# A change to a kernel

A Trainium2 kernel in raw Bass. Each change is traced through the code before it is run; then its result is given, and at the end why.

## The inputs

From the reference program:

~~~python
D_MODEL = 2048
BATCH = 1
SEQ = 256
DEPTH = 2
DEC_BATCH = 8
DEC_SEQ = 8
PAST_LEN = 2048
PAGE_SIZE = 128
W_GLA = 3 * D_MODEL // 8
W_LRU = 3 * D_MODEL // 8
W_RET = D_MODEL - W_GLA - W_LRU
H_GLA = 4
DV_GLA = W_GLA // H_GLA
DK_GLA = DV_GLA // 2
GLA_RANK = 16
GLA_TAU = 16.0
H_LRU = 8
BLK_LRU = W_LRU // H_LRU
LRU_CONV = 4
LRU_C = 8.0
H_RET = 4
DK_RET = W_RET // H_RET
DV_RET = W_RET // H_RET
ROPE_BASE = 10000.0
D_FF = 5632
FFN_CONV = 3
CHUNK = 64
EPS = 1e-6
IN_SIZES = (H_GLA * DK_GLA, H_GLA * DK_GLA, W_GLA, GLA_RANK, W_GLA, W_LRU, W_LRU, W_RET, W_RET, W_RET, W_RET)
N_IN = sum(IN_SIZES)
kernel_name = "hymba_gla_rglru_retention_convffn_step"
~~~

The reference program's inputs, by name, type and shape:

~~~text
x_prompt: float32 [1, 256, 2048]
x_sample: float32 [8, 8, 2048]
state_gla: float32 [2, 8, 4, 96, 192]
state_ret: float32 [2, 8, 4, 128, 128]
state_lru: float32 [2, 8, 768]
state_lru_conv: float32 [2, 8, 3, 768]
state_ffn_conv: float32 [2, 8, 2, 11264]
c_prompt: float32 [1, 2048]
c_sample: float32 [8, 2048]
norm1_g: float32 [2, 2048]
norm2_g: float32 [2, 2048]
final_g: float32 [2048]
w_ada: float32 [2, 2048, 12288]
b_ada: float32 [2, 12288]
w_in: float32 [2, 2048, 5904]
gla_w_alpha: float32 [2, 16, 384]
gla_b_alpha: float32 [2, 384]
gla_norm_g: float32 [2, 768]
lru_conv_w: float32 [2, 4, 768]
lru_conv_b: float32 [2, 768]
lru_w_a: float32 [2, 8, 96, 96]
lru_b_a: float32 [2, 768]
lru_w_x: float32 [2, 8, 96, 96]
lru_b_x: float32 [2, 768]
lru_lambda: float32 [2, 768]
ret_norm_g: float32 [2, 512]
w_out: float32 [2, 2048, 2048]
ffn_w_up: float32 [2, 2048, 11264]
ffn_conv_w: float32 [2, 3, 11264]
ffn_conv_b: float32 [2, 11264]
ffn_w_down: float32 [2, 5632, 2048]
~~~

## The kernel

This version passes the check below. Parts that the changes do not touch are left out, as marked.

~~~python
import concourse.bass as bass
from concourse import mybir
from concourse.alu_op_type import AluOpType as ALU
from contextlib import ExitStack
import math
D = 2048
DEPTH = 2
SEQ = 256
NS, TS = 8, 8
T = SEQ + NS * TS
W3 = 768
WR = 512
# ... lines 13 to 18 left out
P = 128
KC = D // P
NB_FF = 2 * D_FF // P
EPS = 1e-6
QSCALE = DK ** -0.5
SP = slice(0, SEQ)
# ... lines 25 to 36 stand in the diff
G_OUT = 200
G_UP, G_DOWN = [], []
_g = G_OUT + 64
# ... lines 40 to 45 left out
C_N1, C_N2, C_BADA = 0, 16, 32
C_GN, C_CW, C_CB, C_BA, C_BX, C_LAM, C_RN, C_FG, C_AL = 128, 134, 158, 164, 170, 176, 182, 186, 202
C_FF = 256
SH1, SC1, GA1, SH2, SC2, GA2 = (16 * i for i in range(6))
LEVELS = (64, 32, 16, 8, 4, 2, 1, 0)
def gla_segments(h):
    if h % 2 == 0:
        return [(h // 2 * 3, 0, 128, 0), (h // 2 * 3 + 1, 0, 64, 128)]
# ... lines 54 to 60 stand in the diff
        lay += [f"kvs{h}_{i}" for i in range(4)]
    lay += ["hs"] + [f"bc{j}" for j in range(6)]
    lay += ["lcv", "lco0", "lco1"] + [f"gate{g}_{j}" for j in range(6) for g in range(2)] + ["lho0", "lho1"]
    lay += [f"rvt{t}" for t in range(3)]
# ... lines 65 to 70 stand in the diff
    for part, names in enumerate((pro, lay, epi)):
        for i, name in enumerate(names):
            b = i % 4
# ... lines 74 to 83 stand in the diff
        spot = [base]
        def at(name, shape, dt, offset):
            return nc.alloc_sbuf_tensor_at(name, shape, dt, offset=offset)
# ... lines 87 to 94 left out
        m_at = spot[0]
        MH = new("MH", [P, KC, T], f32r)
        ML = new("ML", [P, KC, T], f32r)
        RAW = new("RAW", [P, 4, 4, 256], f32)
# ... lines 99 to 103 left out
        PAR = new("PAR", [P, 608], f32)
        MOD = new("MOD", [P, 96, 9], f32)
        CACT = new("CACT", [P, KC, 9], f32)
# ... lines 107 to 118 left out
        SEL = CST[0:64, 296:304]
        BLK = T * 4
        STG = at("STG", [P, 7, 128], f32, z_at)
# ... lines 122 to 127 stand in the diff
        DE = at("DE", [DK, H, T], f32, m_at + 14336)
        QP = at("QP", [DK, 2, T], f32, m_at + 19456)
        KP = at("KP", [DK, 2, T], f32, m_at + 22016)
        LA2 = at("LA2", [DK, H, T], f32, m_at + 19456)
# ... lines 132 to 170 left out
        OUTF = at("OUTF", [18, 2, 512], f32, z_at + 12 * BLK)
        YO = at("YO", [P, 3, D], f32, m_at)
        PS = ctx.enter_context(nc.psum_tensor("PS", [P, 8, 512], f32))
        def sem(name):
# ... lines 175 to 180 stand in the diff
        pair_free = [sem("pair_free0"), sem("pair_free1")]
        job_done = sem("job_done")
        bank_free = [sem(f"bank_free{i}") for i in range(4)]
# ... lines 184 to 264 left out
        def bank(name):
            return PS[:, 4 + JOB[name][2], :]
        def freed(name):
# ... lines 268 to 282 stand in the diff
            Q_DOWN.append(q + 2 * n)
            q += 2 * n + 8
        assert q == PANELS
# ... lines 286 to 288 left out
        w_ada, w_in, w_out = rows2(I["w_ada"]), rows2(I["w_in"]), rows2(I["w_out"])
        w_up, w_down = rows2(I["ffn_w_up"]), rows2(I["ffn_w_down"])
        @block.sync
        def _(sp):
            def load(s, src, width=256):
                sp.dma_start(RAW[:, s, :, 0:width], src).then_inc(raw_loaded[s], 16)
            def unit(l, m, s, src, width=256):
                sp.wait_ge(split_ready, l * GRANULES + 2 * m + 2)
                load(s, src, width)
            def block_of(w, row, col, width=256):
                return w[bass.ds(row, 512), bass.ds(col, width)].rearrange("(c p) n -> p c n", p=P)
            with sp.Fori(0, DEPTH) as l:
# ... lines 301 to 312 stand in the diff
                        unit(l, i * 4 + u, u, block_of(w_in, l * D + 512 * u, i * 192, 192), 192)
                n0 = 16
                for col, width in ((768, 256), (1024, 256), (1280, 256), (1552, 256), (1536, RANK)):
                    for u in range(4):
                        unit(l, n0 + u, u, block_of(w_in, l * D + 512 * u, col, width), width)
                    n0 += 4
                with sp.Fori(0, 16) as i:
# ... lines 320 to 326 stand in the diff
                first = 0
                for n, k in zip(PARTS, DOWN_K):
                    with sp.Fori(0, n) as i:
# ... lines 330 to 343 left out
        def _(pool):
# ... lines 345 to 354 left out
            with pool.Fori(0, DEPTH) as l:
# ... lines 356 to 409 left out
                pool.dma_start(SLC[:], I["state_lru_conv"].rearrange("l b k w -> (l b k) w")[bass.ds(l * 24, 24), :]).then_inc(lru_in, 16)
                pool.dma_start(SLH[:], I["state_lru"].rearrange("l b w -> (l b) w")[bass.ds(l * 8, 8), :]).then_inc(lru_in, 16)
                hold(lru_rows, l * 2 + 1)
                pool.dma_start(O["lconv_p"].rearrange("l b k w -> (l b k) w")[bass.ds(l * 3, 3), :], OLC[0:3, :]).then_inc(lru_out, 16)
                pool.dma_start(O["lconv_s"].rearrange("l b k w -> (l b k) w")[bass.ds(l * 24, 24), :], OLC[3:27, :]).then_inc(lru_out, 16)
                hold(lru_rows, l * 2 + 2)
                pool.dma_start(O["lru_p"].rearrange("l b w -> (l b) w")[bass.ds(l, 1), :], OLH[0:1, :]).then_inc(lru_out, 16)
                pool.dma_start(O["lru_s"].rearrange("l b w -> (l b) w")[bass.ds(l * 8, 8), :], OLH[1:9, :]).then_inc(lru_out, 16)
# ... lines 418 to 445 left out
        def _(act):
            A = nc.scalar.activation
            def drain():
                nc.scalar.drain()
            def signal(s, n=1):
                nc.scalar.drain().then_inc(s, n)
            def his(l, rounds, first, n=8):
                for g in range(first, first + n):
                    s, half, value = loaded(l, rounds, g)
                    if half == 0:
# ... lines 456 to 462 stand in the diff
                    src = src.rearrange("p (a b) -> p a b", a=out.shape[1])
                return A(out, src, func, **kw)
            def squares(l, n, src, ready, value):
                act.wait_ge(ready, value)
# ... lines 467 to 470 left out
            def hn_his(l, n):
                with act.Fori(0, KC // 2) as i:
                    act.wait_ge(hn_f32, l * 32 + 16 * n + i * 2 + 2)
                    for j in range(2):
                        A(HH[:, bass.ds(i * 2 + j, 1)], TMP[:, j:j + 1], ACT.Copy).then_inc(hn_hi, 1)
            act.wait_ge(job_done, job_value("c", 0))
            A(CACT[:], bank("c")[:, 0:144].rearrange("p (k s) -> p k s", k=KC), ACT.Silu).then_inc(freed("c"), 1)
# ... lines 478 to 483 stand in the diff
                    for j in range(2):
                        his(l, i * 2 + j, LOOK)
                        act.wait_ge(split_used, panel_used(l, i * 16 + 8 * j + 8))
                        A(Z[0:DK, bass.ds(i * 4 + 2 * j, 2), :], PS[0:DK, 2 * j:2 * j + 2, 0:T], ACT.Copy).then_inc(pair_free[j], 1)
                for j in range(4):
                    his(l, 0, G_V + 8 * j + LOOK)
                    act.wait_ge(split_used, panel_used(l, G_V + 8 * j + 8))
                    pr = j % 2
                    A(Z[:, 8 + 2 * j:10 + 2 * j, :], PS[:, 2 * pr:2 * pr + 2, 0:T], ACT.Copy).then_inc(pair_free[pr], 1)
                his(l, 0, G_GLR + LOOK)
                take("glr", l, TMP[0:RANK, 0, :], (0, T), slice(0, RANK)).then_inc(freed("glr"), 1)
                signal(glr_ready)
                with act.Fori(0, 8) as i:
                    for j in range(2):
                        his(l, i * 2 + j, G_REST + LOOK)
                        act.wait_ge(split_used, panel_used(l, i * 16 + G_REST + 8 * j + 8))
                        A(Z[:, bass.ds(i * 4 + (16 + 2 * j), 2), :], PS[:, 2 * j:2 * j + 2, 0:T], ACT.Copy).then_inc(pair_free[j], 1)
# ... lines 501 to 510 left out
                for t, (_, n) in enumerate(tiles):
                    take(f"vt{t}_0", l, VTM[0:n, t, 0:512], (0, 512), slice(0, n)).then_inc(freed(f"vt{t}_0"), 1)
                    take(f"vt{t}_1", l, VTM[0:n, t, 512:768], (0, 256), slice(0, n)).then_inc(freed(f"vt{t}_1"), 1)
                signal(v_ready)
                for h in range(H):
                    for k in range(7):
                        n = T if LEVELS[k] <= 4 else SEQ
                        act.wait_ge(diff_ready, l * 32 + (8 * h + k + 1))
# ... lines 519 to 524 stand in the diff
                    A(EB[:, h % 2, 0:2], BC[:, h, 127:256:128], ACT.Exp)
                    A(EB[:, h % 2, 2:10], BC[:, h, 263:320:8], ACT.Exp)
                    signal(decay_ready)
                    take(f"kt{h}", l, KTM[:, 0:2, :], (0, 192))
                    take(f"kt{h}", l, KTM[0:64, 2, :], (192, 288), slice(0, 64)).then_inc(freed(f"kt{h}"), 1)
                    signal(ktm_ready)
                    take(f"kv{h}_0", l, ST[:, 8, :], (0, DV), slice(0, DK)).then_inc(freed(f"kv{h}_0"), 1)
                    signal(s1_ready)
                    for i, (tile, r0, n, _) in enumerate(gla_segments(h)):
                        take(f"o{h}_{i}", l, Z[r0:r0 + n, 8 + tile, :], (0, T), slice(r0, r0 + n)).then_inc(freed(f"o{h}_{i}"), 1)
                drain()
                A(Z[:, 0:6, :], Z[:, 8:14, :], ACT.Square).then_inc(osq_ready, 1)
                A(Z[:, 14:20, :], Z[:, 14:20, :], ACT.Silu).then_inc(gates_ready, 1)
                act.wait_ge(hms_ready, l * 2 + 1)
                A(TMP[0:H, 1, :], TMP[0:H, 1, :], ACT.Sqrt).then_inc(hrms_ready, 1)
                act.wait_ge(mix_f32, l * 3 + 1)
                A(MH[:, 0:6, :], Z[:, 8:14, :], ACT.Copy).then_inc(mix_hi, 1)
                drain()
                A(XE[:, :, 3:259], Z[:, 20:26, SP], ACT.Copy)
                A(XE[:, :, 259:347].rearrange("p j (b k) -> p j b k", k=11)[:, :, :, 3:11],
                  Z[:, 20:26, SS].rearrange("p j (b k) -> p j b k", k=TS), ACT.Copy)
                signal(xe_ready)
# ... lines 547 to 551 left out
                take("lco0", l, OLC[:, 0:512], (0, 512), slice(0, 27)).then_inc(freed("lco0"), 1)
                take("lco1", l, OLC[:, 512:768], (0, 256), slice(0, 27)).then_inc(freed("lco1"), 1)
                signal(lru_rows)
                for j in range(6):
                    for g, (dst, c) in enumerate(((GR, C_BA), (GI, C_BX))):
                        take(f"gate{g}_{j}", l, dst[:, j, :], (0, T), func=ACT.Sigmoid,
                             bias=PAR[:, c + j:c + j + 1]).then_inc(freed(f"gate{g}_{j}"), 1)
# ... lines 559 to 566 left out
                take("lho0", l, OLH[:, 0:512], (0, 512), slice(0, 9)).then_inc(freed("lho0"), 1)
                take("lho1", l, OLH[:, 512:768], (0, 256), slice(0, 9)).then_inc(freed("lho1"), 1)
# ... lines 569 to 571 left out
                A(MH[:, 6:12, :], GR[:], ACT.Copy).then_inc(mix_hi, 1)
# ... lines 573 to 579 left out
                for t, (_, n) in enumerate(tiles):
                    take(f"rvt{t}", l, RVT[0:n, t, :], (0, 512), slice(0, n)).then_inc(freed(f"rvt{t}"), 1)
                signal(v_ready)
                act.wait_ge(rtab_in, l * 80 + 80)
                for h in range(H):
                    take(f"rkt{h}", l, RKT[:, 0:2, :], (0, 256), scale=KD[:, 0, h:h + 1])
                    take(f"rkt{h}", l, RKT[0:64, 2, :], (256, 384), slice(0, 64),
                         scale=KD[0:64, 1, h:h + 1]).then_inc(freed(f"rkt{h}"), 1)
                    signal(ktm_ready)
                    take(f"rkv{h}_0", l, RST[:, 8, :], (0, DR)).then_inc(freed(f"rkv{h}_0"), 1)
                    signal(s1_ready)
                    take(f"ro{h}", l, Z[:, 40 + h, :], (0, T)).then_inc(freed(f"ro{h}"), 1)
                drain()
                A(Z[:, 36:40, :], Z[:, 40:44, :], ACT.Square).then_inc(osq_ready, 1)
                A(Z[:, 44:48, :], Z[:, 44:48, :], ACT.Silu).then_inc(gates_ready, 1)
                act.wait_ge(hms_ready, l * 2 + 2)
# ... lines 596 to 601 stand in the diff
                hn_his(l, 1)
                first = 0
                for p, (n, k) in enumerate(zip(PARTS, DOWN_K)):
                    with act.Fori(0, n) as i:
                        for side in range(2):
                            his(l, i * 2 + side, G_UP[p] + LOOK)
                            if side:
                                act.wait_ge(conv_done, l * 44 + i * 2 + (2 * first + 3))
                                A(YC[:, 0:2, 0:336], YC[:, 0:2, 0:336], ACT.Silu).then_inc(silu_done, 1)
                            act.wait_ge(split_used, panel_used(l, i * 16 + (G_UP[p] + 8 * side + 8)))
                            act.wait_ge(conv_done, l * 44 + i * 2 + (2 * first + side + 1))
                            A(EXT[:, 2 * side:2 * side + 2, 2:258], PS[:, 2 * side:2 * side + 2, SP], ACT.Copy)
                            A(EXT[:, 2 * side:2 * side + 2, 258:338].rearrange("p j (b k) -> p j b k", k=10)[:, :, :, 2:10],
                              PS[:, 2 * side:2 * side + 2, SS].rearrange("p j (b k) -> p j b k", k=TS), ACT.Copy).then_inc(pair_free[side], 1)
                            signal(ext_ready)
                        act.wait_ge(hid_f32, l * 22 + i + (first + 1))
                        A(MH[:, bass.ds(i * 2, 2), :], HF[:], ACT.Copy).then_inc(hid_hi, 1)
# ... lines 619 to 621 left out
                    else:
                        job = 0
                        for q in range(8):
                            his(l, 0, G_DOWN[p] + 6 * q + LOOK, 6 if q < 7 else 2)
                            for _ in range(3 if q < 6 else 2):
                                if job >= 2:
                                    act.wait_ge(rows_out[job % 2], l * 352 + 32 * (job // 2))
                                take(f"xo{job}", l, OUTF[:, job % 2, :], (0, 512), slice(0, 18)).then_inc(freed(f"xo{job}"), 1)
# ... lines 630 to 639 left out
            for t, (_, n) in enumerate(tiles):
                for k in range(4):
                    take(f"y{t}_{k}", 0, YO[0:n, t, 512 * k:512 * k + 512], (0, 512), slice(0, n)).then_inc(freed(f"y{t}_{k}"), 1)
                signal(y_rows)
        @block.vector
        def _(dve):
            V = nc.vector
            HHf, MHf = HH[:].bitcast(f32), MH[:].bitcast(f32)
            def drain():
                V.drain()
            def signal(s, n=1):
                V.drain().then_inc(s, n)
            def los(l, rounds, first, n=8):
                for g in range(first, first + n):
                    s, half, _ = loaded(l, rounds, g)
                    dve.wait_ge(hi_ready, l * GRANULES + rounds * 8 + (g + 1))
                    V.tensor_tensor(WLO[:, g % 4], RAW[:, s, half:half + 2, :], WHI[:, g % 4].bitcast(f32),
                                    ALU.subtract).then_inc(split_ready, 1)
            def job_wait(name, l):
                dve.wait_ge(job_done, job_value(name, l))
            def rms(l, n, name, count):
                job_wait(name, l)
                V.tensor_scalar(RS[:], bank(name)[:, 0:T], 1.0 / D, EPS, ALU.mult, ALU.add).then_inc(freed(name), 1)
# ... lines 663 to 666 left out
            def apply_norm(l, n, sc, sh):
                with dve.Fori(0, KC // 2) as i:
# ... lines 669 to 679 left out
                    V.tensor_tensor(tmp, tmp, b.unsqueeze(3).broadcast_to([P, 2, NS, TS]), ALU.add)
                    signal(hn_f32, 2)
                    for j in range(2):
                        dve.wait_ge(hn_hi, l * 32 + 16 * n + i * 2 + (j + 1))
# ... lines 684 to 689 stand in the diff
                drain()
                dve.wait_ge(split_used, value)
                for j in range(2):
                    x = X[:, bass.ds(i * 2 + j, 1), SP]
# ... lines 694 to 697 left out
                V.drain().then_inc(pair_free[pr], 1)
# ... lines 699 to 704 left out
            for t, (tok, n) in enumerate(tiles):
                for k in range(4):
                    job_wait(f"x{t}_{k}", 0)
                    V.tensor_copy(X[:, 4 * k:4 * k + 4, tok],
                                  bank(f"x{t}_{k}").rearrange("p (j t) -> p j t", j=4)[:, :, 0:n]).then_inc(freed(f"x{t}_{k}"), 1)
            signal(x_new)
            dve.wait_ge(consts_in, 32)
            with dve.Fori(0, DEPTH) as l:
                drain()
                for i, (c, n, np_) in enumerate(((0, 128, P), (128, 74, P), (256, 88, P), (344, 88, P), (432, 88, P),
                                                (520, 88, P), (C_AL, 4, DK))):
                    job_wait(f"par{i}", l)
# ... lines 717 to 732 stand in the diff
                with dve.Fori(0, 4) as i:
                    los(l, i, LOOK)
                for j in range(4):
# ... lines 736 to 739 left out
                for h in range(H):
                    job_wait(f"alpha{h}", l)
                    V.tensor_scalar(DE[:, h, :], bank(f"alpha{h}")[0:DK, 0:T], PAR[0:DK, C_AL + h:C_AL + h + 1], None,
                                    ALU.add).then_inc(freed(f"alpha{h}"), 1)
# ... lines 744 to 754 left out
                for h in range(H):
                    s = h % 2
                    V.memset(ATT[:, s, :], 0.0)
                    def diff(k):
                        hs, n = LEVELS[k], T if LEVELS[k] <= 4 else SEQ
# ... lines 760 to 763 left out
                    def pick(k):
                        n = 320 if LEVELS[k] <= 4 else SEQ
                        job_wait(f"lev{h}_{k}", l)
# ... lines 767 to 773 left out
                        op.then_inc(freed(f"lev{h}_{k}"), 1)
# ... lines 775 to 798 left out
                    V.tensor_tensor(KTMM[:], KTM[0:64, 2:3, :].broadcast_to([64, NS, DK]),
                                    SEL.unsqueeze(2).broadcast_to([64, NS, DK]), ALU.mult).then_inc(ktmm_ready, 1)
                    dve.wait_ge(state_in, l * 128 + 16 * (h + 1))
                    job_wait(f"kv{h}_1", l)
                    V.scalar_tensor_tensor(ST[:, 9, :], ST[:, 8, :], EB[:, s, 1:2], bank(f"kv{h}_1")[0:DK, 0:DV],
                                           ALU.mult, ALU.add).then_inc(freed(f"kv{h}_1"), 1)
                    for i in range(4):
                        job_wait(f"kvs{h}_{i}", l)
# ... lines 807 to 810 left out
                        op.then_inc(freed(f"kvs{h}_{i}"), 1)
                    signal(state_new)
                def head_norm(n, name, bcs, width, c, z0, gate, count):
                    job_wait(name, l)
                    V.tensor_scalar(TMP[0:H, 1, :], bank(name)[0:H, 0:T], 1.0 / width, EPS, ALU.mult, ALU.add).then_inc(freed(name), 1)
# ... lines 816 to 833 left out
                V.tensor_copy(H0[:], bank("lcv")[:, 144:192].rearrange("p (j b) -> p j b", j=6)).then_inc(freed("lcv"), 1)
# ... lines 835 to 861 left out
                V.tensor_tensor(GR[:], GR[:], C8[:, 2, :].unsqueeze(2).broadcast_to([P, 6, T]), ALU.mult).then_inc(la_ready, 1)
# ... lines 863 to 867 left out
                V.scalar_tensor_tensor(GR[:], AA[:], 1.0, GR[:], ALU.add, ALU.mult).then_inc(em_ready, 1)
# ... lines 869 to 896 left out
                for h in range(H):
                    s = h % 2
                    V.tensor_tensor(RQE[:, s, :], Z[:, 32 + h, :], QD[:, h, :], ALU.mult)
                    job_wait(f"rqk{h}", l)
# ... lines 901 to 903 left out
                    V.tensor_tensor(RAT[0:64, s, SS], b[0:64, SS], RD[0:64, h, 128:192], ALU.mult).then_inc(freed(f"rqk{h}"), 1)
                    signal(att_ready)
                    dve.wait_ge(ktm_ready, l * 8 + (h + 5))
                    V.tensor_tensor(RKM[:], RKT[0:64, 2:3, :].broadcast_to([64, NS, DR]),
                                    SEL.unsqueeze(2).broadcast_to([64, NS, DR]), ALU.mult).then_inc(ktmm_ready, 1)
                    dve.wait_ge(state_in, l * 128 + 16 * (h + 5))
                    g = math.exp(128 * math.log1p(-2.0 ** (-5 - h))), math.exp(TS * math.log1p(-2.0 ** (-5 - h)))
                    job_wait(f"rkv{h}_1", l)
                    V.scalar_tensor_tensor(RST[:, 9, :], RST[:, 8, :], g[0], bank(f"rkv{h}_1")[:, 0:DR],
                                           ALU.mult, ALU.add).then_inc(freed(f"rkv{h}_1"), 1)
                    for i in range(2):
                        job_wait(f"rkvs{h}_{i}", l)
                        st = RST[:, 4 * i:4 * i + 4, :]
                        V.scalar_tensor_tensor(st, st, g[1], bank(f"rkvs{h}_{i}").rearrange("p (a b) -> p a b", a=4),
                                               ALU.mult, ALU.add).then_inc(freed(f"rkvs{h}_{i}"), 1)
                    signal(state_new)
                dve.wait_ge(gates_ready, l * 3 + 3)
# ... lines 921 to 926 stand in the diff
                    for _ in range(3 if q < 6 else 2):
                        job_wait(f"hist{job}", l)
                        V.tensor_copy(HIST[:, 4 * job:4 * job + 4, :],
                                      bank(f"hist{job}")[:, 0:64].rearrange("p (a b) -> p a b", a=4)).then_inc(freed(f"hist{job}"), 1)
# ... lines 931 to 936 left out
                first = 0
                for p, (n, k) in enumerate(zip(PARTS, DOWN_K)):
                    with dve.Fori(0, n) as i:
                        for side in range(2):
# ... lines 941 to 947 left out
                            dve.wait_ge(ext_ready, l * 44 + i * 2 + (2 * first + side + 1))
# ... lines 949 to 959 left out
                        dve.wait_ge(silu_done, l * 22 + i + (first + 1))
# ... lines 961 to 964 left out
                        dve.wait_ge(hid_hi, l * 22 + i + (first + 1))
                        V.tensor_tensor(ML[:, bass.ds(i * 2, 2), :], HF[:], MHf[:, bass.ds(i * 2, 2), :], ALU.subtract).then_inc(hid_ready, 1)
# ... lines 967 to 976 left out
            job_wait("ssf", 0)
            V.tensor_scalar(RS[:], bank("ssf")[:, 0:T], 1.0 / D, EPS, ALU.mult, ALU.add).then_inc(freed("ssf"), 1)
# ... lines 979 to 982 left out
            for k in range(KC):
                V.scalar_tensor_tensor(SQ[:, k, :], X[:, k, :], PAR[:, C_FG + k:C_FG + k + 1], RS[:], ALU.mult, ALU.mult).then_inc(hn_f32, 1)
        @block.tensor
        def _(pe):
            def mm(out, w, x, start, stop):
                return nc.tensor.matmul(out, w, x, start=start, stop=stop)
            def more(out, w, x):
                return nc.tensor.matmul(out, w, x, start=False, stop=True, skip_group_check=True)
            def begin(name, l):
                pe.wait_ge(freed(name), bank_value(name, l))
                return bank(name)
            def granules(l, rounds, first, k0, pr, act_h, act_l, widths, last, n, ready=None, out=None):
                for g in range(n):
# ... lines 996 to 998 left out
                    pe.wait_ge(split_ready, l * GRANULES + rounds * 8 + (first + g + 9))
# ... lines 1000 to 1014 left out
            def panel(l, rounds, first, pr, free, act_h, act_l, widths=FULL, n=8, ready=None):
                pe.wait_ge(pair_free[pr], free)
                granules(l, rounds, first, 0, pr, act_h, act_l, widths, 2 * n - 1, n, ready)
            def ones_sum(name, l, value):
                b = begin(name, l)
                for k in range(KC):
                    if k % 4 == 0:
# ... lines 1022 to 1027 stand in the diff
                for out, src in pieces:
                    op = nc.tensor.transpose(out, src, IDENT[0:src.shape[0], 0:src.shape[0]])
                op.then_inc(job_done, 1)
# ... lines 1031 to 1038 left out
            pe.wait_ge(c_ready, 1)
            with pe.Fori(0, DEPTH) as l:
                pe.wait_ge(params_in, l * 272 + 272)
# ... lines 1042 to 1057 stand in the diff
                    for j in range(2):
                        panel(l, i * 2 + j, 0, j, pair_value(l, Q_QK // 2 + i), HH, HL, ((0, DK), (DK, DK)), ready=hn1)
                for j in range(4):
                    panel(l, 0, G_V + 8 * j, j % 2, pair_value(l, (Q_V + j) // 2), HH, HL)
                begin("glr", l)
                granules(l, 0, G_GLR, 0, 0, HH, HL, ((0, 128),), KC - 1, 8, out=bank("glr"))
                with pe.Fori(0, 8) as i:
                    for j in range(2):
# ... lines 1066 to 1081 stand in the diff
                            q, kk = QP[:, k % 2, :], KP[:, k % 2, :]
                        else:
                            q, kk = Z[0:DK, h, :], Z[0:DK, 4 + h, :]
# ... lines 1085 to 1093 stand in the diff
                    pe.wait_ge(ktm_ready, l * 8 + (h + 1))
                    b = begin(f"kv{h}_0", l)
                    mm(b[0:DK, 0:DV], KTM[:, 0, :], VTM[:, 0, v0:v0 + DV], True, True).then_inc(job_done, 1)
                    pe.wait_ge(att_ready, l * 8 + (h + 1))
# ... lines 1098 to 1103 stand in the diff
                        mm(b[:, 128:256], VTM[:, 1, v], ATT[:, s, 128:256], True, False)
                        mm(b[:, 128:256], ST[:, 8, c:c + m], QP[:, 1, 128:256], False, True)
                        mm(b[:, 256:320], VTM[0:64, 2, v], ATT[0:64, s, 256:320], True, True)
                        for e in range(NS):
# ... lines 1108 to 1121 stand in the diff
                    op = mm(b[0:H, 0:T], HIND[:, j, :], Z[:, j, :], j == 0, j == 5)
# ... lines 1123 to 1146 stand in the diff
                        for i, (k, c, r, w) in enumerate(parts):
                            args = b[r:r + w, 0:T], GW[g][:, q + k, c:c + w], XC[:, q + k, :]
                            op = more(*args) if i else mm(*args, True, True)
# ... lines 1150 to 1175 stand in the diff
                    b = begin(f"ro{h}", l)
                    mm(b[:, 0:128], RVT[:, 0, v], RAT[:, s, 0:128], True, True)
                    mm(b[:, 128:256], RVT[:, 1, v], RAT[:, s, 128:256], True, False)
                    mm(b[:, 128:256], RST[:, 8, :], RQE[:, s, 128:256], False, True)
                    mm(b[:, 256:320], RVT[0:64, 2, v], RAT[0:64, s, 256:320], True, True)
                    for e in range(NS):
# ... lines 1182 to 1195 stand in the diff
                    op = mm(b[0:H, 0:T], RIND[:, j, :], Z[:, 36 + j, :], j == 0, j == 3)
# ... lines 1197 to 1204 stand in the diff
                    panel(l, 0, G_OUT + 8 * q, q % 2, pair_value(l, (Q_OUT + q) // 2), MH, ML)
                    if q == 0:
                        pe.wait_ge(hist_in, l * 16 + 16)
# ... lines 1208 to 1215 left out
                first = 0
                for p, (n, k) in enumerate(zip(PARTS, DOWN_K)):
# ... lines 1218 to 1222 left out
                    def hidden(k):
                        pe.wait_ge(hid_ready, l * 22 + (first - n + k // 2))
# ... lines 1225 to 1237 left out
            pe.wait_ge(hn_f32, DEPTH * 32 + KC)
# ... lines 1239 to 1246 left out
PAST = 2048
# ... lines 1248 to 1251 left out
def constants():
# ... lines 1253 to 1266 left out
    for k, hs in enumerate(LEVELS):
# ... lines 1268 to 1276 left out
    pos = np.concatenate([np.arange(SEQ), PAST + np.tile(np.arange(TS), NS)]).astype(np.float32)
# ... lines 1278 to 1296 left out
def kernel(**inputs):
# ... lines 1298 to 1303 left out
    I = {n: nc.dram_tensor(f"in_{n}", a.shape, mybir.dt.from_np(a.dtype), kind="ExternalInput").ap() for n, a in arrays.items()}
# ... lines 1305 to 1308 left out
~~~

## The check

Each version is built for the chip and then run in the instruction-level simulator with its race detector on. The run must end, and the outputs must be finite and agree with the reference within bounds. A version can fail by a data race, a semaphore race, a deadlock, NaN or inf, wrong values, a read of memory that it has not written, or a refusal by the build. The simulator fills memory that was never written with NaN and refuses most reads of bytes that still belong to an earlier tile.

## Change 1, to the kernel above

~~~diff
--- before.py
+++ after.py
@@ -25,12 +25,15 @@
 SS = slice(SEQ, T)
 ADA_PANELS = 6 * D // 256
 ADA_UNITS = 4 * ADA_PANELS
+ADA_FIRST = ADA_PANELS // 3
+ADA_LATE = 4 * (ADA_PANELS - ADA_FIRST)
 W_IN_UNITS = 4 * 25
 PARTS = (8, 8, 6)
 DOWN_K = (4, 4, 3)
 MAIN_UNITS = W_IN_UNITS + 32 + sum(8 * n for n in PARTS) + sum(8 * k for k in DOWN_K)
 UNITS = ADA_UNITS + MAIN_UNITS
 GRANULES = 2 * MAIN_UNITS
+LATE_AT = W_IN_UNITS + 2
 PANELS = ADA_PANELS + 24 + 8 + 2 * sum(PARTS) + 24
 LOOK = 4
 G_QK, G_V, G_GLR, G_REST = 0, 32, 64, 72
@@ -54,7 +57,7 @@
     return [(h // 2 * 3 + 1, 64, 64, 0), (h // 2 * 3 + 2, 0, 128, 64)]
 def psum_jobs():
     pro = ["c"] + [f"x{t}_{k}" for t in range(3) for k in range(4)]
-    lay = [f"par{i}" for i in range(7)] + ["ss1", "glr"]
+    lay = [f"par{i}" for i in range(7)] + ["ss1", "mod0", "glr"]
     lay += [f"alpha{h}" for h in range(H)] + [f"vt{t}_{k}" for t in range(3) for k in range(2)]
     for h in range(H):
         lay += [f"lev{h}_{i}" for i in range(8)] + [f"kt{h}", f"kv{h}_0", f"o{h}_0", f"o{h}_1", f"kv{h}_1"]
@@ -65,6 +68,7 @@
     for h in range(H):
         lay += [f"rqk{h}", f"rkt{h}", f"rkv{h}_0", f"ro{h}", f"rkv{h}_1", f"rkvs{h}_0", f"rkvs{h}_1"]
     lay += ["rhs"] + [f"rbc{j}" for j in range(4)]
+    lay += ["mod1", "mod2"]
     lay += [f"hist{j}" for j in range(22)] + ["ss2"] + [f"xo{j}" for j in range(22)]
     epi = ["ssf"] + [f"y{t}_{k}" for t in range(3) for k in range(4)]
     table, per_bank = {}, [[0] * 4, [0] * 4, [0] * 4]
@@ -74,10 +78,15 @@
             table[name] = (part, i, b, per_bank[part][b])
             per_bank[part][b] += 1
     return table, [len(pro), len(lay)], per_bank
+def late_units(names):
+    first = list(names).index("alpha0") + 1
+    return {name: v for v, name in enumerate(list(names)[first:first + ADA_LATE])}
 def build(nc, I, O):
     f32, f32r, u8 = mybir.dt.float32, mybir.dt.float32r, mybir.dt.uint8
     ACT = mybir.ActivationFunctionType
     JOB, NJOB, NBANK = psum_jobs()
+    LATE = late_units(JOB)
+    assert JOB["mod1"][1] > JOB[list(LATE)[-1]][1]
     ctx = ExitStack()
     with ctx:
         base = (nc.sbuf_base + 31) // 32 * 32
@@ -122,6 +131,8 @@
         XIN = at("XIN", [P, 3, D], f32, z_at + 8 * BLK)
         CIN = at("CIN", [9, D], f32, z_at + 28 * BLK)
         SQ = at("SQ", [P, KC, T], f32, z_at + 16 * BLK)
+        ROWS = at("ROWS", [9, ADA_LATE // 4 * 256], f32, m_at - 2 * KC * BLK)
+        assert ADA_LATE // 4 * 256 * 4 <= 2 * KC * BLK
         VTM = at("VTM", [P, 3, W3], f32, m_at)
         MSK = at("MSK", [P, 8, 192], f32, m_at)
         BC = at("BC", [DK, H, T], f32, m_at + 9216)
@@ -175,6 +186,7 @@
             return ctx.enter_context(nc.semaphore(name))
         raw_loaded = [sem(f"raw_loaded{i}") for i in range(4)]
         ada_used = sem("ada_used")
+        rows_mod = sem("rows_mod")
         hi_ready = sem("hi_ready")
         split_ready = sem("split_ready")
         split_used = sem("split_used")
@@ -268,15 +280,17 @@
             return bank_free[JOB[name][2]]
         def loaded(l, rounds, g):
             u = g // 2
-            return u % 4, g % 2 * 2, (l * (UNITS // 4) + rounds + ((ADA_UNITS + u) // 4 + 1)) * 16
+            pos = 4 * ADA_FIRST + u + (ADA_LATE if u >= LATE_AT else 0)
+            return u % 4, g % 2 * 2, (l * (UNITS // 4) + rounds + (pos // 4 + 1)) * 16
         def panel_used(l, g_end):
             return l * GRANULES + g_end + LOOK
         def pair_value(l, k):
             return l * (PANELS // 2) + k + 1
-        Q_QK = ADA_PANELS
+        Q_QK = ADA_FIRST
         Q_V = Q_QK + 4
         Q_REST = Q_V + 4
-        Q_OUT = Q_REST + 16
+        Q_LATE = Q_REST + 16
+        Q_OUT = Q_LATE + ADA_LATE // 4
         Q_UP, Q_DOWN, q = [], [], Q_OUT + 8
         for n in PARTS:
             Q_UP.append(q)
@@ -301,12 +315,12 @@
                 for u in range(4):
                     sp.wait_ge(split_ready, l * GRANULES + 2 * u + 2)
                     load(u, block_of(w_ada, l * D + 512 * u, 0))
-                with sp.Fori(1, ADA_PANELS) as i:
+                with sp.Fori(1, ADA_FIRST) as i:
                     for u in range(4):
                         sp.wait_ge(ada_used, l * ADA_UNITS + i * 4 + (u - 3))
                         load(u, block_of(w_ada, l * D + 512 * u, i * 256))
                 for u in range(4):
-                    sp.wait_ge(ada_used, l * ADA_UNITS + (ADA_UNITS - 3 + u))
+                    sp.wait_ge(ada_used, l * ADA_UNITS + (4 * ADA_FIRST - 3 + u))
                     load(u, block_of(w_in, l * D + 512 * u, 0, 192), 192)
                 with sp.Fori(1, 4) as i:
                     for u in range(4):
@@ -320,7 +334,21 @@
                     for u in range(4):
                         unit(l, i * 4 + n0 + u, u, block_of(w_in, l * D + 512 * u, i * 256 + 1808))
                 n0 += 64
-                with sp.Fori(0, 8) as i:
+                for u in range(2):
+                    unit(l, n0 + u, u, block_of(w_out, l * D + 512 * u, 0))
+                for u in range(4):
+                    sp.wait_ge(split_ready, l * GRANULES + 2 * (LATE_AT + u) + 2)
+                    load((2 + u) % 4, block_of(w_ada, l * D + 512 * u, 256 * ADA_FIRST))
+                with sp.Fori(1, ADA_LATE // 4) as i:
+                    for u in range(4):
+                        sp.wait_ge(ada_used, l * ADA_UNITS + i * 4 + (4 * ADA_FIRST - 3 + u))
+                        load((2 + u) % 4, block_of(w_ada, l * D + 512 * u, i * 256 + 256 * ADA_FIRST))
+                for u in range(2, 6):
+                    sp.wait_ge(ada_used, l * ADA_UNITS + (ADA_UNITS - 5 + u))
+                    load(u % 4, block_of(w_out, l * D + 512 * (u % 4), u // 4 * 256))
+                for u in range(6, 8):
+                    unit(l, n0 + u, u % 4, block_of(w_out, l * D + 512 * (u % 4), 256))
+                with sp.Fori(2, 8) as i:
                     for u in range(4):
                         unit(l, i * 4 + n0 + u, u, block_of(w_out, l * D + 512 * u, i * 256))
                 n0 += 32
@@ -456,7 +484,17 @@
                         act.wait_ge(raw_loaded[s], value)
                     act.wait_ge(split_used, l * GRANULES + rounds * 8 + (g + 1))
                     A(WHI[:, g % 4], RAW[:, s, half:half + 2, :], ACT.Copy).then_inc(hi_ready, 1)
+            late = [0]
+            def late_rows(l, name):
+                if name not in LATE:
+                    return
+                while 4 * late[0] + 3 <= LATE[name]:
+                    q = late[0]
+                    act.wait_ge(ada_used, l * ADA_UNITS + 4 * (ADA_FIRST + q + 1))
+                    A(ROWS[:, 256 * q:256 * q + 256], PS[0:9, q % 2 * 2, 0:256], ACT.Copy).then_inc(pair_free[q % 2], 1)
+                    late[0] += 1
             def take(name, l, out, cols, rows=slice(0, P), func=ACT.Copy, **kw):
+                late_rows(l, name)
                 act.wait_ge(job_done, job_value(name, l))
                 src = bank(name)[rows, cols[0]:cols[1]]
                 if len(out.shape) == 3:
@@ -478,6 +516,11 @@
             signal(c_ready)
             with act.Fori(0, DEPTH) as l:
                 squares(l, 0, X, x_new, l * 24 + 1)
+                with act.Fori(0, ADA_FIRST // 2) as i:
+                    for j in range(2):
+                        act.wait_ge(ada_used, l * ADA_UNITS + i * 8 + (4 * j + 4))
+                        A(ROWS[:, bass.ds(i * 512 + 256 * j, 256)], PS[0:9, 2 * j, 0:256], ACT.Copy).then_inc(pair_free[j], 1)
+                signal(rows_mod)
                 his(l, 0, 0, LOOK)
                 hn_his(l, 0)
                 with act.Fori(0, 2) as i:
@@ -519,6 +562,8 @@
                         A(DE[:, k % 2, 0:n], DE[:, k % 2, 0:n], ACT.Abs)
                         drain()
                         A(DE[:, k % 2, 0:n], DE[:, k % 2, 0:n], ACT.Exp, scale=-1.0).then_inc(decay_ready, 1)
+                        if k:
+                            late_rows(l, f"lev{h}_{k - 1}")
                     act.wait_ge(diff_ready, l * 32 + (8 * h + 8))
                     A(DE[:, 2, :], DE[:, 2, :], ACT.Exp)
                     A(DE[:, 3, :], BC[:, h, :], ACT.Exp)
@@ -596,6 +641,8 @@
                 A(TMP[0:H, 1, :], TMP[0:H, 1, :], ACT.Sqrt).then_inc(hrms_ready, 1)
                 act.wait_ge(mix_f32, l * 3 + 3)
                 A(MH[:, 12:16, :], Z[:, 40:44, :], ACT.Copy).then_inc(mix_hi, 1)
+                late_rows(l, list(LATE)[-1])
+                signal(rows_mod)
                 for q in range(8):
                     his(l, 0, G_OUT + 8 * q + LOOK)
                 squares(l, 1, X, x_mid, l * 8 + 8)
@@ -684,6 +731,15 @@
                         V.tensor_tensor(HL[:, bass.ds(i * 2 + j, 1)], TMP[:, j:j + 1], HHf[:, bass.ds(i * 2 + j, 1)],
                                         ALU.subtract).then_inc(hn_ready, 1)
                 drain()
+            def modulation(l, name, first):
+                job_wait(name, l)
+                V.tensor_tensor(MOD[:, first:first + 32, :], bank(name)[:, 0:288].rearrange("p (m s) -> p m s", s=9),
+                                PAR[:, C_BADA + first:C_BADA + first + 32].unsqueeze(2).broadcast_to([P, 32, 9]),
+                                ALU.add).then_inc(freed(name), 1)
+                drain()
+            def scale_by(sc, c):
+                V.scalar_tensor_tensor(MOD[:, sc:sc + 16, :], MOD[:, sc:sc + 16, :], 1.0,
+                                       PAR[:, c:c + 16].unsqueeze(2).broadcast_to([P, 16, 9]), ALU.add, ALU.mult)
             def add_back(l, gate, i, pr, done, value):
                 drain()
                 V.tensor_copy(GS[:], MOD[:, bass.ds(i * 2 + gate, 2), :])
@@ -717,16 +773,8 @@
                     V.tensor_copy(PAR[0:np_, c:c + n], bank(f"par{i}")[0:np_, 0:n]).then_inc(freed(f"par{i}"), 1)
                 signal(par_ready)
                 rms(l, 0, "ss1", 0)
-                with dve.Fori(0, ADA_PANELS // 2) as i:
-                    for j in range(2):
-                        dve.wait_ge(ada_used, l * ADA_UNITS + i * 8 + (4 * j + 4))
-                        V.tensor_tensor(MOD[:, bass.ds(i * 4 + 2 * j, 2), :], PS[:, 2 * j:2 * j + 2, 0:9],
-                                        PAR[:, bass.ds(i * 4 + (C_BADA + 2 * j), 2)].unsqueeze(2).broadcast_to([P, 2, 9]),
-                                        ALU.add).then_inc(pair_free[j], 1)
-                drain()
-                for sc, c in ((SC1, C_N1), (SC2, C_N2)):
-                    V.scalar_tensor_tensor(MOD[:, sc:sc + 16, :], MOD[:, sc:sc + 16, :], 1.0,
-                                           PAR[:, c:c + 16].unsqueeze(2).broadcast_to([P, 16, 9]), ALU.add, ALU.mult)
+                modulation(l, "mod0", 0)
+                scale_by(SC1, C_N1)
                 los(l, 0, 0, LOOK)
                 drain()
                 apply_norm(l, 0, SC1, SH1)
@@ -921,6 +969,9 @@
                 head_norm(1, "rhs", "rbc", DR, C_RN, 40, 44, 4)
                 dve.wait_ge(mix_hi, l * 3 + 3)
                 V.tensor_tensor(ML[:, 12:16, :], Z[:, 40:44, :], MHf[:, 12:16, :], ALU.subtract).then_inc(mix_ready, 1)
+                modulation(l, "mod1", 32)
+                modulation(l, "mod2", 64)
+                scale_by(SC2, C_N2)
                 job = 0
                 for q in range(8):
                     los(l, 0, G_OUT + 8 * q + LOOK)
@@ -1022,6 +1073,25 @@
                         pe.wait_ge(sq_ready, value + k // 4 + 1)
                     op = mm(b[:, 0:T], ONES, SQ[:, k, :], k == 0, k == KC - 1)
                 op.then_inc(job_done, 1)
+            def ada_unit(u, s, value, pr):
+                pe.wait_ge(raw_loaded[s], value)
+                for c in range(4):
+                    op = mm(PS[0:9, 2 * pr, 0:256], CACT[:, 4 * u + c, :], RAW[:, s, c, :],
+                            4 * u + c == 0, 4 * u + c == KC - 1)
+                op.then_inc(ada_used, 1)
+            def ahead(name, l):
+                if name in LATE:
+                    v = LATE[name]
+                    q, u = v // 4, v % 4
+                    if u == 0:
+                        pe.wait_ge(pair_free[q % 2], pair_value(l, (Q_LATE + q) // 2))
+                    pos = 4 * ADA_FIRST + LATE_AT + v
+                    ada_unit(u, pos % 4, (l * (UNITS // 4) + (pos // 4 + 1)) * 16, q % 2)
+            def mod_turn(l, k):
+                pe.wait_ge(rows_mod, l * 2 + k + 1)
+                for i in range(k + 1):
+                    turn(f"mod{k + i}", l, [(bank(f"mod{k + i}")[:, 9 * m:9 * m + 9],
+                                             ROWS[:, 4096 * i + 128 * m:4096 * i + 128 * m + 128]) for m in range(32)])
             def turn(name, l, pieces):
                 begin(name, l)
                 pe.sem_inc(turns, 1)
@@ -1042,16 +1112,12 @@
                 for i, (r, c) in enumerate(((128, 128), (74, 128), (88, 128), (88, 128), (88, 128), (88, 128), (4, DK))):
                     turn(f"par{i}", l, [(bank(f"par{i}")[0:c, 0:r], STG[0:r, i, 0:c])])
                 ones_sum("ss1", l, l * 8)
-                with pe.Fori(0, ADA_PANELS // 2) as i:
+                with pe.Fori(0, ADA_FIRST // 2) as i:
                     for j in range(2):
                         pe.wait_ge(pair_free[j], pair_value(l, i))
                         for u in range(4):
-                            pe.wait_ge(raw_loaded[u], (l * (UNITS // 4) + i * 2 + (j + 1)) * 16)
-                            for c in range(4):
-                                for m in range(2):
-                                    op = mm(PS[:, 2 * j + m, 0:9], RAW[:, u, c, 128 * m:128 * m + 128],
-                                            CACT[:, 4 * u + c, :], 4 * u + c == 0, 4 * u + c == KC - 1)
-                            op.then_inc(ada_used, 1)
+                            ada_unit(u, u, (l * (UNITS // 4) + i * 2 + (j + 1)) * 16, j)
+                mod_turn(l, 0)
                 def hn1(k):
                     pe.wait_ge(hn_ready, l * 32 + k)
                 with pe.Fori(0, 2) as i:
@@ -1066,16 +1132,19 @@
                         panel(l, i * 2 + j, G_REST, j, pair_value(l, Q_REST // 2 + i), HH, HL)
                 pe.wait_ge(glr_ready, l + 1)
                 for h in range(H):
+                    ahead(f"alpha{h}", l)
                     b = begin(f"alpha{h}", l)
                     mm(b[0:DK, 0:T], WAL[:, DK * h:DK * h + DK], TMP[0:RANK, 0, :], True, True).then_inc(job_done, 1)
                 pe.wait_ge(z_ready, l + 1)
                 for t, (tok, n) in enumerate(tiles):
                     for k in range(2):
+                        ahead(f"vt{t}_{k}", l)
                         b = bank(f"vt{t}_{k}")
                         turn(f"vt{t}_{k}", l, [(b[0:n, 128 * j:128 * j + 128], Z[:, 8 + 4 * k + j, tok]) for j in range(4 - 2 * k)])
                 for h in range(H):
                     s = h % 2
                     for k in range(8):
+                        ahead(f"lev{h}_{k}", l)
                         b = begin(f"lev{h}_{k}", l)
                         if k < 7:
                             pe.wait_ge(qk_ready, l * 64 + (16 * h + 2 * k + 2))
@@ -1085,9 +1154,11 @@
                         for tok, n in (tiles if LEVELS[k] <= 4 else tiles[0:2]):
                             op = mm(b[0:n, tok], kk[:, tok], q[:, tok], True, True)
                         op.then_inc(job_done, 1)
+                    ahead(f"kt{h}", l)
                     pe.wait_ge(qk_ready, l * 64 + (16 * h + 16))
                     b = bank(f"kt{h}")
                     turn(f"kt{h}", l, [(b[0:n, DK * t:DK * t + DK], KP[:, 1, tok]) for t, (tok, n) in enumerate(tiles)])
+                    ahead(f"kv{h}_0", l)
                     if h == 0:
                         pe.wait_ge(v_ready, l * 2 + 1)
                     v0 = DV * h
@@ -1098,6 +1169,7 @@
                     pe.wait_ge(s1_ready, l * 8 + (h + 1))
                     pe.wait_ge(state_in, l * 128 + 16 * (h + 1))
                     for i, (_, r0, m, c) in enumerate(gla_segments(h)):
+                        ahead(f"o{h}_{i}", l)
                         b = begin(f"o{h}_{i}", l)[r0:r0 + m]
                         v = slice(v0 + c, v0 + c + m)
                         mm(b[:, 0:128], VTM[:, 0, v], ATT[:, s, 0:128], True, True)
@@ -1108,14 +1180,17 @@
                             tok = slice(SEQ + TS * e, SEQ + TS * e + TS)
                             op = more(b[:, tok], ST[:, e, c:c + m], QP[:, 1, tok])
                         op.then_inc(job_done, 1)
+                    ahead(f"kv{h}_1", l)
                     b = begin(f"kv{h}_1", l)
                     mm(b[0:DK, 0:DV], KTM[:, 1, :], VTM[:, 1, v0:v0 + DV], True, True).then_inc(job_done, 1)
                     pe.wait_ge(ktmm_ready, l * 8 + (h + 1))
                     for i in range(4):
+                        ahead(f"kvs{h}_{i}", l)
                         b = begin(f"kvs{h}_{i}", l)
                         for j in range(2):
                             op = mm(b[0:DK, DV * j:DV * j + DV], KTMM[:, 2 * i + j, :], VTM[0:64, 2, v0:v0 + DV], True, True)
                         op.then_inc(job_done, 1)
+                ahead("hs", l)
                 b = begin("hs", l)
                 pe.wait_ge(osq_ready, l * 2 + 1)
                 for j in range(6):
@@ -1123,24 +1198,28 @@
                 op.then_inc(job_done, 1)
                 pe.wait_ge(hrs_ready, l * 2 + 1)
                 for j in range(6):
+                    ahead(f"bc{j}", l)
                     b = begin(f"bc{j}", l)
                     h = j // 3 * 2
                     halves = ((h, 0, 64), (h + 1, 64, 64)) if j % 3 == 1 else ((h + j % 3 // 2, 0, 128),)
                     for hh, r, w in halves:
                         op = mm(b[r:r + w, 0:T], IDENT[0:H, hh:hh + 1].broadcast_to([H, w]), TMP[0:H, 0, :], True, True)
                     op.then_inc(job_done, 1)
+                ahead("lcv", l)
                 pe.wait_ge(lru_in, l * 224 + 224)
                 b = bank("lcv")
                 turn("lcv", l, [(b[:, 24 * j:24 * j + 24], SLC[:, 128 * j:128 * j + 128]) for j in range(6)]
                      + [(b[:, 144 + 8 * j:152 + 8 * j], SLH[:, 128 * j:128 * j + 128]) for j in range(6)])
                 pe.wait_ge(lco_ready, l + 1)
                 for k in range(2):
+                    ahead(f"lco{k}", l)
                     b = bank(f"lco{k}")
                     turn(f"lco{k}", l, [(b[0:27, 128 * j:128 * j + 128], LCO[:, 4 * k + j, :]) for j in range(4 - 2 * k)])
                 pe.wait_ge(xc_ready, l + 1)
                 for j in range(6):
                     q, m = j // 3 * 3, j % 3
                     for g in range(2):
+                        ahead(f"gate{g}_{j}", l)
                         b = begin(f"gate{g}_{j}", l)
                         parts = (((0, 0, 0, 128), (1, 0, 96, 32)), ((1, 32, 0, 128), (0, 128, 0, 64), (2, 0, 64, 64)),
                                  ((2, 64, 0, 128), (1, 160, 0, 32)))[m]
@@ -1150,26 +1229,32 @@
                         op.then_inc(job_done, 1)
                 pe.wait_ge(lho_ready, l + 1)
                 for k in range(2):
+                    ahead(f"lho{k}", l)
                     b = bank(f"lho{k}")
                     turn(f"lho{k}", l, [(b[0:9, 128 * j:128 * j + 128], LHO[:, 4 * k + j, :]) for j in range(4 - 2 * k)])
                 for t, (tok, n) in enumerate(tiles):
+                    ahead(f"rvt{t}", l)
                     b = bank(f"rvt{t}")
                     turn(f"rvt{t}", l, [(b[0:n, 128 * j:128 * j + 128], Z[:, 40 + j, tok]) for j in range(4)])
                 pe.wait_ge(rope_done, l * 2 + 2)
                 for h in range(H):
                     s = h % 2
                     q, k, v = Z[:, 32 + h, :], Z[:, 36 + h, :], slice(DR * h, DR * h + DR)
+                    ahead(f"rqk{h}", l)
                     b = begin(f"rqk{h}", l)
                     for tok, n in tiles:
                         op = mm(b[0:n, tok], k[:, tok], q[:, tok], True, True)
                     op.then_inc(job_done, 1)
+                    ahead(f"rkt{h}", l)
                     b = bank(f"rkt{h}")
                     turn(f"rkt{h}", l, [(b[0:n, DR * t:DR * t + DR], k[:, tok]) for t, (tok, n) in enumerate(tiles)])
+                    ahead(f"rkv{h}_0", l)
                     if h == 0:
                         pe.wait_ge(v_ready, l * 2 + 2)
                     pe.wait_ge(ktm_ready, l * 8 + (h + 5))
                     b = begin(f"rkv{h}_0", l)
                     mm(b[:, 0:DR], RKT[:, 0, :], RVT[:, 0, v], True, True).then_inc(job_done, 1)
+                    ahead(f"ro{h}", l)
                     pe.wait_ge(att_ready, l * 8 + (h + 5))
                     pe.wait_ge(s1_ready, l * 8 + (h + 5))
                     pe.wait_ge(state_in, l * 128 + 16 * (h + 5))
@@ -1182,14 +1267,17 @@
                         tok = slice(SEQ + TS * e, SEQ + TS * e + TS)
                         op = more(b[:, tok], RST[:, e, :], RQE[:, s, tok])
                     op.then_inc(job_done, 1)
+                    ahead(f"rkv{h}_1", l)
                     b = begin(f"rkv{h}_1", l)
                     mm(b[:, 0:DR], RKT[:, 1, :], RVT[:, 1, v], True, True).then_inc(job_done, 1)
                     pe.wait_ge(ktmm_ready, l * 8 + (h + 5))
                     for i in range(2):
+                        ahead(f"rkvs{h}_{i}", l)
                         b = begin(f"rkvs{h}_{i}", l)
                         for j in range(4):
                             op = mm(b[:, DR * j:DR * j + DR], RKM[:, 4 * i + j, :], RVT[0:64, 2, v], True, True)
                         op.then_inc(job_done, 1)
+                ahead("rhs", l)
                 b = begin("rhs", l)
                 pe.wait_ge(osq_ready, l * 2 + 2)
                 for j in range(4):
@@ -1197,8 +1285,10 @@
                 op.then_inc(job_done, 1)
                 pe.wait_ge(hrs_ready, l * 2 + 2)
                 for j in range(4):
+                    ahead(f"rbc{j}", l)
                     b = begin(f"rbc{j}", l)
                     mm(b[:, 0:T], IDENT[0:H, j:j + 1].broadcast_to([H, 128]), TMP[0:H, 0, :], True, True).then_inc(job_done, 1)
+                mod_turn(l, 1)
                 pe.wait_ge(mix_ready, l * 3 + 3)
                 job = 0
                 for q in range(8):
~~~

### Trace

**Step 1. The hunks, in order.**
- Constants: ADA_FIRST = 48//3 = 16, ADA_LATE = 4·32 = 128, LATE_AT = 102.
- Jobs: `mod0` goes after `ss1`, and `mod1`, `mod2` before `hist0`. All later bank numbers in the layer's list shift.
- `late_units` numbers the 128 jobs that follow `alpha0`.
- ROWS: [9, 8192] f32 at `m_at - 2*KC*BLK`. New semaphore `rows_mod`.
- `loaded`: new `pos`. Q_QK and Q_OUT are redefined and Q_LATE is new.
- sync queue: 16 early ada panels, then 32 late ones between w_out units 101 and 102.
- ScalarE: `late_rows` inside `take` and in the level loop, an early ROWS loop, and two `rows_mod` signals.
- VectorE: `modulation` and `scale_by` replace the MOD loop.
- TensorE: `ada_unit`, `ahead`, `mod_turn`, and an `ahead` before each layer job from `alpha0` to `rbc3`.

**Step 2. RAW slots.** Do slot and count agree for the late loads? Late v has pos = 64+102+v = 166+v. v=0 gives slot 2, and the sync queue loads `(2 + u) % 4` = 2. Its wait is split_ready 2·102+2 = 206. Waits carry an offset of 8, as `first + g + 9` shows, so 198 granules are split, which covers unit 98 in slot 2. v=2 waits 210, so granules 200 and 201 are split. The last REST round covers granules 76+120 = 196 to 203, so that wait is reachable. At i=1, u=0 the wait is ada_used 65, one late unit consumed. At i=31, u=3 it is 124+64 = 188, and v=123 is consumed there. Unit 102 waits 192-5+2 = 189, which means v=124 (slot 2) is consumed. Unit 102's pos is 64+102+128 = 294, slot 2. UNITS = 588, so 147 rounds per layer. The loads agree.

**Step 3. Pair counts.** PANELS = 148, or 74 per pair. Q_QK = 16, Q_V = 20, Q_REST = 24, Q_LATE = 40, Q_OUT = 72. The final q is 80+44+24 = 148, so the assert holds. Late q waits `(40 + q) // 2 + 1`; q=0 needs 21, the starting 1 plus 8+2+2+8 frees. Correct.

**Step 4. Operands.** `mm(PS[0:9, 2 * pr, 0:256], CACT[:, k, :], RAW[...])` has stationary [128,9], moving [128,256] and output [9,256] in one bank, which is legal. The interleaved jobs use banks 4 to 7. By the Trainium skill's page on PSUM, a first matmul clears bits only in its own bank, so the open group in bank 0 or 2 keeps its sum. `mod` transposes are [9,128] to [128,9], 32·9 = 288 columns, within 512. ScalarE reads PSUM and writes SBUF, also legal.

**Step 5. ROWS memory.** It takes 32768 of 40960 bytes below `m_at`. The allocations directly before MH are left out. The assert's `2 * KC * BLK` fits HH and HL, whose last reads before the late phase are the REST panels and glr. Which other buffers share that area is not printed, so this stays open.

**Step 6. mod jobs.** Is TensorE's order the table's order? It runs ss1, ada loop, mod0, then glr; and rbc, mod1, mod2, then hist. It matches. `mod_turn(l, 1)` uses k+i = 1, 2 with offsets 0 and 4096. `rows_mod` waits are 2l+1 and 2l+2, against two signals per layer. Correct.

**Step 7. Late numbering.** alpha1..3 are v 0..2 and vt is 3..8. Head h starts at 9+17h: lev +0..7, kt +8, kv_0 +9, o +10 and +11, kv_1 +12, kvs +13..16. Then hs 77, bc0..5 78..83, lcv 84, lco 85 and 86, gates 87..98, lho 99 and 100, rvt 101..103, and retention from 104. v=127 is rkv3_0.

**Step 8. Can TensorE always get its pair back?** At v=4q it waits for ScalarE's copy of group q-2. That copy happens only in a `late_rows` call whose name has a value of at least 4(q-2)+3 = 4q-5.
- v=8 needs group 0 (value 3). The vt0_0 take has 3. Fine.
- v=16 needs 11. The call for lev0_2 at k=3 has 11. Fine.
- v=24 needs 19. The o0_0 take has 19. Fine.
- v=44 (lev2_1) needs 39. The lev2_0 call at k=1 has 43. It needs the second difference of head 2, not lev2_1.
- v=60 (lev3_0) needs 55. o2_1 has only 54, so the copy comes at head 3, k=1, after `diff_ready` 26. Whether VectorE issues diff(1) before pick(0) is in left-out lines; the separate `diff` and `pick` and the slots `k % 2` suggest it does.
- v=68 needs 63 (lev3_3), v=72 needs 67 (kt3 has 68), v=76 needs 71 (o3_1 has exactly 71). Fine.

**Step 9. The next one, v=80.** It is bc2, q=20, pair 0, and it waits `pair_free[0]` ≥ (40+20)//2+1 = 31 in layer 0. The count is 1+20 plus the even late groups copied. After take o3_1, the loop test 4·18+3 = 75 ≤ 71 is false, so groups 0..17 are done: nine even ones, count 30. Group 18 (v 72..75) must be copied by a call with value at least 75.

Where is ScalarE's next call? After o3_1 the printed lines run without a gap: `drain()`, Square, Silu, `act.wait_ge(hms_ready, l * 2 + 1)`, Sqrt, `act.wait_ge(mix_f32, l * 3 + 1)`, then the copy of `Z[:, 8:14, :]` to MH. The next `take` is lco0, value 85, behind that wait.

**Step 10. Does mix_f32 need bc2?** hms_ready needs only hs (v=77), which is issued. mix_f32 has three values per layer, and its first releases a read of all six Z tiles 8..13, which head_norm makes from the broadcasts bc0..bc5. The increment is in a left-out line, but the passing code reads all six tiles on that one wait, so it must follow bc5. bc2 is not issued: `ahead("bc2", l)` precedes `begin`, and TensorE's waits are in program order.

The circle is TensorE at pair_free[0] ≥ 31, ScalarE at mix_f32 ≥ 1, VectorE at job_done for bc2. No other engine increments `pair_free[0]` in this stretch; VectorE's `add_back` comes with the OUT panels. The circle closes on every schedule.

**Step 11. The other end.** `late_rows(l, list(LATE)[-1])` after the mix copy would flush group 31, but the run does not get there. The retention stretch after rkv3_0 has no late units.

**Step 12. Weighing.** RAW slots, pair counts, job order and operands agree. The ROWS placement is open and only possible as a fault. The stall at bc2 in layer 0 is certain from the printed numbers. The forecast is a deadlock with TensorE, ScalarE and VectorE waiting in a ring.

Verdict before the run: it deadlocks (chance of passing: 4 in 100).

### Result

The version deadlocked.

~~~text
DeadlockException: Deadlock detected!
simulate(): machine quiescent with 7 timeline(s) still parked — deadlock:
  Core 0: DVE waits for PE, PE waits for ACT, ACT waits for DVE.
  The program has branches, so an instruction said to be still to come may never run.
  Core 0: DVE is stuck at I-5902 (TensorScalarPtr, kernel.py:869): job_done (Sem111) is 104 and must be >= 105. PE I-8051 (Matmult, kernel.py:1099) adds 1 on each pass of its loop, and PE is stuck in that loop at I-10453; 207 more instructions would add to it.
  Core 0: PE is stuck at I-10453 (EventSemaphore, just before kernel.py:1039): pair_free0 (Sem109) is 30 and must be >= 31. ACT I-2234 (Activation, kernel.py:522) adds 1 on each pass of its loop, and ACT is stuck in that loop at I-3220; 33 more instructions would add to it.
  Core 0: ACT is stuck at I-3220 (Activation, kernel.py:586): mix_f32 (Sem157) is 0 and must be >= 1. DVE I-5916 (TensorTensor, kernel.py:872) would add 1, but comes 8 instructions after I-5902, where DVE is stuck; 2 more instructions would add to it.
  Core 0: SP is stuck at I-14919 (FusedRegOps, just before kernel.py:308): ada_used (Sem104) is 144 and must be >= 145. PE I-8137 (Matmult, kernel.py:1039) adds 1 on each pass of its loop, and PE is stuck in that loop at I-10453; 135 more instructions would add to it.
  Core 0: PL is stuck at I-1707 (EventSemaphore, just before kernel.py:429): mix_ready (Sem159) is 0 and must be >= 1. DVE I-5923 (TensorTensor, kernel.py:877) would add 1, but comes 10 instructions after I-5902, where DVE is stuck; 2 more instructions would add to it.
~~~

## Trying a fix

Steps 8 to 10 found this ring. The message confirms it: TensorE has `pair_free0` 30 of 31, ScalarE `mix_f32` 0 of 1, VectorE `job_done` 104 of 105. ScalarE must copy group 18 before its `mix_f32` wait, where no `late_rows` call stands.

~~~diff
--- before.py
+++ after.py
@@ -583,4 +583,5 @@
                 act.wait_ge(hms_ready, l * 2 + 1)
                 A(TMP[0:H, 1, :], TMP[0:H, 1, :], ACT.Sqrt).then_inc(hrms_ready, 1)
+                late_rows(l, "bc1")
                 act.wait_ge(mix_f32, l * 3 + 1)
                 A(MH[:, 0:6, :], Z[:, 8:14, :], ACT.Copy).then_inc(mix_hi, 1)
~~~

Value 79 copies groups 18 and 19. Their last unit precedes `bc1`, which needs only the earlier Sqrt, so bc2 (80) and lcv (84) get their pairs. The `lco0` take copies group 20 before 88, and the later takes satisfy 92 to 124. The PSUM and semaphore counts stay unchanged. The main risk is a buffer in a left-out line that shares ROWS' memory during the LRU or retention stretch, which the deadlock would have hidden. Chance of passing: 72 in 100.

The patched version passed the check.

The patched version passed: the ring at bc2 is gone and no second fault showed, though it was not run on a chip. One call cures the fault. The wait on `mix_f32` already stood behind bc1, so no overlap is given up. A call after the head loop could copy group 18 as well. In the forecast, "which needs only the earlier Sqrt" is false: bc1 also waits for `hrs_ready` and its bank.

## Why change 1 failed

Waits in one engine's stream block what follows, as the code's queues show; a buffer's release must not stand behind a wait that needs the work it releases. Before the change the pairs were idle between the REST and OUT panels. VectorE freed the ada pairs in its own loop, so no layer job in that stretch waited for one. A chip would hang too, because the ring is made of real semaphore waits.

The trace in hindsight. Steps 9 and 10 decided it, with the exact values 30 and 31 and the right three engines. Step 11 is false: "`late_rows(l, list(LATE)[-1])` after the mix copy would flush group 31". The take of rkv3_0 has value 127 and 4·31+3 = 127, so group 31 is copied there and that call finds nothing. Step 10 inferred the mix_f32 increment from left-out lines; the message confirms it comes after the blocked job. Step 8 guessed the order of diff and pick; the run got past head 3 in layer 0, which settles that it does not block there. Step 5's ROWS placement raised no report in the patched version, which leaves ROWS in place.

To carry over. When work is interleaved into one engine's stream and its buffers are freed by calls scattered through another's, compute for each new wait which call frees the buffer, and check that no wait ahead of that call depends on work behind the new wait.
